# A change to a kernel

A Trainium2 kernel in raw Bass. Each change is traced through the code before it is run; then its result is given, and at the end why.

## The inputs

From the reference program:

~~~python
D_MODEL = 1024
BATCH = 1
SEQ = 1024
DEPTH = 1
DEC_BATCH = 1
DEC_SEQ = 64
PAST_LEN = 2048
CHUNK = 64
D_MIX = D_MODEL
POOL_WIDTH = D_MIX // 2
POOL_WINDOWS = (2, 4, 8, 16)
N_POOL_GROUPS = len(POOL_WINDOWS)
POOL_GROUP_W = POOL_WIDTH // N_POOL_GROUPS
POOL_HIST = max(POOL_WINDOWS) - 1
HEAD_DIM = 64
N_HEADS = (D_MIX - POOL_WIDTH) // HEAD_DIM
N_KV_HEADS = 2
GQ = N_HEADS // N_KV_HEADS
ATTN_WIDTH = N_HEADS * HEAD_DIM
KV_WIDTH = N_KV_HEADS * HEAD_DIM
IN_WIDTH = POOL_WIDTH + ATTN_WIDTH + 2 * KV_WIDTH
WINDOW = 128
PREV_CHUNKS = WINDOW // CHUNK
N_EXPERTS = 64
TOP_K = 6
N_EXPERT_GROUPS = 8
TOPK_GROUPS = 4
D_EXPERT = 256
D_SHARED = 256
ROUTED_SCALE = 2.5
EXPERT_BLOCK = 128
NORM_EPS = 1e-6
kernel_name = 'streaming_pool_swa_sink_moe'
_drawn_inputs = setup_inputs
def setup_inputs(seed: int = 0) -> dict:
    key = jax.random.key(seed)
    ks = jax.random.split(key, 24)
    def nrm(k, shape, scale):
        return jax.random.normal(k, shape, jnp.float32) * scale
    kv_rows = min(WINDOW, PAST_LEN)
    return {
        'x_prompt': nrm(ks[0], (BATCH, SEQ, D_MODEL), 1.0),
        'x_sample': nrm(ks[1], (DEC_BATCH, DEC_SEQ, D_MODEL), 1.0),
        'c_prompt': nrm(ks[2], (BATCH, D_MODEL), 1.0),
        'c_sample': nrm(ks[3], (DEC_BATCH, D_MODEL), 1.0),
        'state_pool': nrm(ks[4], (DEPTH, DEC_BATCH, POOL_HIST, POOL_WIDTH), 1.0),
        'cache_k': nrm(ks[5], (DEPTH, DEC_BATCH, kv_rows, N_KV_HEADS, HEAD_DIM), 1.0),
        'cache_v': nrm(ks[6], (DEPTH, DEC_BATCH, kv_rows, N_KV_HEADS, HEAD_DIM), 1.0),
        'w_ada': nrm(ks[7], (DEPTH, D_MODEL, 6 * D_MODEL), 0.5 * D_MODEL ** -0.5),
        'b_ada': nrm(ks[8], (DEPTH, 6 * D_MODEL), 0.02),
        'norm_gains': 1.0 + nrm(ks[9], (DEPTH, 4, D_MODEL), 0.05),
        'w_in': nrm(ks[10], (DEPTH, D_MODEL, IN_WIDTH), D_MODEL ** -0.5),
        'w_pool': nrm(ks[11], (DEPTH, N_POOL_GROUPS, POOL_GROUP_W, POOL_GROUP_W), POOL_GROUP_W ** -0.5),
        'pool_scale': 1.0 + nrm(ks[12], (DEPTH, POOL_WIDTH), 0.05),
        'attn_sinks': nrm(ks[13], (DEPTH, N_HEADS), 0.5),
        'w_out': nrm(ks[14], (DEPTH, D_MIX, D_MODEL), D_MIX ** -0.5),
        'w_router': nrm(ks[15], (DEPTH, D_MODEL, N_EXPERTS), D_MODEL ** -0.5),
        'router_bias': nrm(ks[16], (DEPTH, N_EXPERTS), 0.01),
        'w_gate': nrm(ks[17], (DEPTH, N_EXPERTS, D_MODEL, D_EXPERT), D_MODEL ** -0.5),
        'w_up': nrm(ks[18], (DEPTH, N_EXPERTS, D_MODEL, D_EXPERT), D_MODEL ** -0.5),
        'w_down': nrm(ks[19], (DEPTH, N_EXPERTS, D_EXPERT, D_MODEL), D_EXPERT ** -0.5),
        'ws_gate': nrm(ks[20], (DEPTH, D_MODEL, D_SHARED), D_MODEL ** -0.5),
        'ws_up': nrm(ks[21], (DEPTH, D_MODEL, D_SHARED), D_MODEL ** -0.5),
        'ws_down': nrm(ks[22], (DEPTH, D_SHARED, D_MODEL), D_SHARED ** -0.5),
    }
def setup_inputs(seed=0):
    import zlib
    import numpy as np
    out = dict(_drawn_inputs(seed))
    spreads = {}
    factors = {'attn_sinks': 8.0}
    for name, (base, spread) in spreads.items():
        noise = np.random.default_rng([zlib.crc32(name.encode()), seed]).standard_normal(out[name].shape)
        drawn = base * np.exp(spread * noise) if base else spread * noise
        out[name] = __import__('jax').numpy.asarray(drawn.astype(out[name].dtype))
    for name, factor in factors.items():
        out[name] = (out[name] * factor).astype(out[name].dtype)
    return out
~~~

## The kernel

This version passes the check below. Parts that the changes do not touch are left out, as marked.

~~~python
from contextlib import ExitStack
import concourse.bass as bass
from concourse import mybir
F32 = mybir.dt.float32
F32R = mybir.dt.float32r
BF16 = mybir.dt.bfloat16
I32 = mybir.dt.int32
U32 = mybir.dt.uint32
ALU = mybir.AluOpType
ACT = mybir.ActivationFunctionType
AX = mybir.AxisListType
P = 128
D = 1024
KD = D // P
SEQ, DEC = 1024, 64
N = SEQ + DEC
NT = -(-N // P)
ROWS = [min(P, N - P * t) for t in range(NT)]
CHUNK = 64
PW = 512
# ... lines 21 to 23 left out
HD = 64
# ... lines 25 to 29 left out
DE = 256
KF = DE // P
SCALE_R = 2.5
EPS = 1e-6
MAX_TILES = -(-(N * TOPK + NE * P) // P)
# ... lines 35 to 38 left out
RING = 4
# ... lines 40 to 43 left out
UL = HIST + SEQ + HIST + DEC
US = HIST + SEQ
KL = SEQ + WIN + DEC
BLOCKS = [(0, 512), (512, 512), (1024, DEC)]
CHUNKS = [(0, 0, 64, "v", -1), (64, 0, 128, "v", 0)]
for _c in range(2, SEQ // CHUNK):
    CHUNKS.append((64 * _c, 64 * (_c - 2), 192, "odd" if _c % 2 else "v", (_c - 2) // 2))
CHUNKS.append((SEQ, SEQ, 192, "v", SEQ // P))
def build(nc, x_prompt, x_sample, c_prompt, c_sample, state_pool, cache_k, cache_v, w_ada, b_ada,
# ... lines 53 to 55 left out
    with ExitStack() as ctx:
        def sb(name, shape, dt=F32):
            return ctx.enter_context(nc.sbuf_tensor(name, shape, dt))
        def sem(name):
            return ctx.enter_context(nc.semaphore(name))
        h2_rows = nc.dram_tensor("h2_rows", (N, D), F32, kind="Internal").ap()
        x1_rows = nc.dram_tensor("x1_rows", (N, D), F32, kind="Internal").ap()
        y_acc = nc.dram_tensor("y_acc", (N + P, D), F32, kind="Internal").ap()
        BIG, TR, XS, RW = RING * WSLOT, KD * N, NT * D, 4 * 2 * D
        arena = sb("arena", [P, BIG + TR + XS + RW])
        big = arena[:, 0:BIG]
        tr = arena[:, BIG:BIG + TR]
        xs = arena[:, BIG + TR:BIG + TR + XS]
# ... lines 69 to 80 left out
        mods = sb("mods", [P, 2 * KD, 2])
        a1 = sb("a1", [P, KD, 2])
        ident = sb("ident", [P, P])
# ... lines 84 to 93 left out
        ss = sb("ss", [P, NT])
        rstd = sb("rstd", [P, NT])
# ... lines 96 to 113 left out
        hT = tr[:, :].rearrange("p (k n) -> p k n", k=KD)
        def tr_at(at, n):
            return tr[:, at:at + n]
        xg = [tr_at(0, D), tr_at(D, D)]
        yw = [tr_at(2 * D, D), tr_at(3 * D, D)]
        oh = tr_at(4 * D, NT * P // 2).bitcast(BF16).rearrange("p (t s) -> p t s", t=NT)
        sg = tr_at(5 * D, DE)
        act_m = tr_at(5 * D + DE, DE)
        def f32r_tiles(name, where, k):
            return f32r_at(name, where, k * P)[:, :].rearrange("p (k n) -> p k n", k=k)
        xTh, xTl = f32r_tiles("xTh", BIG + 6 * D, KD), f32r_tiles("xTl", BIG + 7 * D, KD)
        aT = nc.alloc_sbuf_tensor_at("aT", [P, DE], F32, offset=SBUF_AT + 4 * (BIG + 5 * D + 2 * DE))[:, :]\
            .rearrange("p (k n) -> p k n", k=KF)
        def at(a, n):
# ... lines 128 to 134 stand in the diff
        wo = at(WSLOT, KD * D).rearrange("p (k n) -> p k n", k=KD)
        vat = WSLOT + KD * INW
        vt = at(vat, 10 * KV).rearrange("p (t n) -> p t n", n=KV)
        sF = WSLOT + KD * D
        tmpf = at(sF, D)
        junkf = at(sF + D, D)
        h2p = [at(sF + 2 * D, D), at(sF + 3 * D, D)]
        assert sF + 4 * D <= 3 * WSLOT and vat + 10 * KV <= 3 * WSLOT and NJ * N + KL <= WSLOT
        u = at(3 * WSLOT, NG * UL).rearrange("p (g n) -> p g n", g=NG)
        vodd = at(3 * WSLOT + NG * UL, 8 * KV).rearrange("p (t n) -> p t n", n=KV)
        assert NG * UL + 8 * KV <= WSLOT
        wpool = at(vat + 10 * KV, NG * P).rearrange("p (g n) -> p g n", g=NG)
# ... lines 147 to 151 left out
        def g_buf(n):
            at_g[0] += n
            assert at_g[0] <= WSLOT - 2 * D
            return at(at_g[0] - n, n)
        shy = [g_buf(D), g_buf(D)]
        sgs, ups, acts = g_buf(DE), g_buf(DE), g_buf(DE)
        actTs = g_buf(KF * P).rearrange("p (k n) -> p k n", k=KF)
        def x1_t(t):
            return at(WSLOT + D * t, D)
        def y_t(t):
            return at((3 * WSLOT + D * t) % BIG, D)
        def xf(t):
# ... lines 164 to 169 stand in the diff
        def s_buf(n):
            at_s[0] += n
            assert at_s[0] <= NT * D
            return xs[:, at_s[0] - n:at_s[0]]
        piece = [s_buf(D) for _ in range(PIECES)]
        acc = [s_buf(D), s_buf(D)]
        brow, grow = s_buf(D), s_buf(D)
        stin, ckin, stg = s_buf(PW)[0:HIST, :], s_buf(KV), s_buf(P)[0:100, :]
        at_s[0] = 0
        probs = [s_buf(768).rearrange("p (j n) -> p j n", j=NJ) for _ in range(3)]
# ... lines 180 to 208 left out
        ps = ctx.enter_context(nc.psum_tensor("ps", [P, 8, 512], F32))
        def bank(b):
            return ps[:, b, :]
        def pair(b):
            return ps[:, b:b + 2, :].rearrange("p b n -> p (b n)")
# ... lines 214 to 220 left out
        mrow_s = sem("mrow_s")
        mcol_mm = sem("mcol_mm")
        x_in = [sem(f"x_in{t}") for t in range(NT)]
# ... lines 224 to 227 left out
        sil_s = sem("sil_s")
        ada_mm = sem("ada_mm")
        mods_s = sem("mods_s")
        row_mm = sem("row_mm")
        row_s = sem("row_s")
        dchain = sem("dchain")
        achain = sem("achain")
        pchain = sem("pchain")
        ss_s = sem("ss_s")
        ms_s = sem("ms_s")
        sq_s = sem("sq_s")
        rstd_s = sem("rstd_s")
        xn_s = sem("xn_s")
# ... lines 241 to 246 stand in the diff
        proj_mm = sem("proj_mm")
        ev_s = sem("ev_s")
        outs_mm = sem("outs_mm")
        outs_ev = sem("outs_ev")
        stored = sem("stored")
        outs_st = sem("outs_st")
        pool_st = sem("pool_st")
        wpool_s = sem("wpool_s")
        dstep = sem("dstep")
        pool_turn = sem("pool_turn")
        pooled = sem("pooled")
# ... lines 258 to 331 left out
            def link(ins):
                n[0] += 1
                ins.then_inc(s, 1)
                eng.wait_ge(s, n[0])
            return link
        def rows_of(prompt, sample, t):
            return prompt[0, P * t:P * (t + 1), :] if t < SEQ // P else sample[0, :, :]
# ... lines 339 to 346 left out
        N_U = len(groups)
        for g in range(3):
            groups.append(("v", g, 0, 0))
        N_V = len(groups)
# ... lines 351 to 359 left out
        ROWS_AT = [6, N_U, N_V + 3, N_V + 9]
        def evac_group(eng, n, kind, c, a, n_):
            src = bank(n % 4)
            def copy(out, in_):
                return eng.activation(out, in_, ACT.Copy)
            if kind == "v":
                if c < 2:
                    return copy(vt[:, 4 * c:4 * c + 4, :], src.rearrange("p (t n) -> p t n", t=4))
                return copy(vt[0:DEC, 9, :], src[0:DEC, 0:KV])
            if kind == "pool":
                out, sc = hT[:, c, a:a + n_], colv[:, 96 + c:97 + c]
                return eng.activation(out, src[:, 0:n_], ACT.Copy, scale=sc)
            if c < NG:
                to = HIST + a if a < SEQ else US + HIST
                return copy(u[:, c, to:to + n_], src[:, 0:n_])
            if c < 8:
                return copy(q[:, a // CHUNK:(a + n_) // CHUNK, c - 4, :],
                            src[:, 0:n_].rearrange("p (c n) -> p c n", n=CHUNK))
# ... lines 378 to 383 stand in the diff
            return lor[:, bass.ds(((e + 1) & (RING - 1)) * WSLOT + m * MAT, n * MAT)]
        def hi_of(e, m, n=1):
            if m == 2:
                return hi_dn[:, bass.ds((e & (HIS - 1)) * WSLOT, MAT)]
            return hi_gu[:, bass.ds((e & (HIS - 1)) * WSLOT + m * MAT, n * MAT)]
        def split_rest(eng, e, m):
            return eng.tensor_tensor(lo_of(e, m), raw_of(e, m), hi_of(e, m).bitcast(F32), ALU.subtract)
        def raw_at(m, s):
            return raw[m][:, s * WSLOT:s * WSLOT + MAT]
        def sh_raw(m):
# ... lines 394 to 411 left out
            for odd in range(2):
                with eng.If((last & 1) == odd):
                    step(last, odd)
        block = ctx.enter_context(nc.Block())
        @block.sync
        def _(sp):
            sp.dma_start(stg[0:48, :], b_ada[0].rearrange("(r n) -> r n", n=P)).then_inc(small_in, 16)
            sp.dma_start(stg[48:80, :], norm_gains[0].rearrange("g (r n) -> (g r) n", n=P)).then_inc(small_in, 16)
            sp.dma_start(stg[80:88, :], c_prompt[0].rearrange("(r n) -> r n", n=P)).then_inc(small_in, 16)
            sp.dma_start(stg[88:96, :], c_sample[0].rearrange("(r n) -> r n", n=P)).then_inc(small_in, 16)
# ... lines 422 to 438 stand in the diff
                sp.dma_start(brow, b_ada[0:1, D * v:D * (v + 1)].to_broadcast([P, D])).then_inc(bg_in, 16)
                if gain_row is not None:
                    sp.dma_start(grow, norm_gains[0, gain_row:gain_row + 1, :].to_broadcast([P, D])).then_inc(bg_in, 16)
                for k in range(KD):
                    m = KD * i + k
                    if m >= PIECES:
                        sp.wait_ge(acc_s, 2 * (m - PIECES + 1))
                    sp.dma_start(piece[m % PIECES], ada_view[:, k, D * v:D * (v + 1)]).then_inc(piece_in[m % PIECES], 16)
            sp.wait_ge(ev_s, N_V)
            sp.dma_start(vodd[0:64, 0:8, :], vt[64:128, 0:8, :]).then_inc(vodd_s, 16)
# ... lines 449 to 453 left out
            for h in range(2):
                src = w_out[0, PW + 256 * h:PW + 256 * (h + 1)].rearrange("(j d) n -> d j n", d=HD)
                sp.dma_start(wo[64 * h:64 * h + 64, NG:NG + NJ, :], src).then_inc(w_out_s, 16)
            def load_gate_up(g, s):
                for m, v in enumerate((gate_v, up_v)):
                    src = v.rearrange("(g s) p n -> s g p n", s=RING)[s, bass.ds(g, 1)].rearrange("a p n -> (a p) n")
                    sp.dma_start(raw_at(m, (s + 1) % RING), src).then_inc(gu_slot[s], 16)
            def load_down(g, s):
                src = down_v.rearrange("(g s) p k n -> s g p k n", s=RING)[s, bass.ds(g, 1)].rearrange("a p k n -> (a p) k n")
                sp.dma_start(raw_at(2, (s + 1) % RING).rearrange("p (k n) -> p k n", k=KF), src).then_inc(dn_slot[s], 16)
# ... lines 464 to 468 left out
            for t in range(3):
                sp.dma_start(xf(t)[0:ROWS[t], :], rows_of(x_prompt, x_sample, t)).then_inc(x_in[t], 16)
# ... lines 471 to 473 left out
            for t in range(NT):
                sp.wait_ge(x1_s, t + 1)
                sp.dma_start(x1_rows[P * t:P * t + ROWS[t], :], xf(t)[0:ROWS[t], :]).then_inc(x1_st[t % 3], 16)
                if 1 <= t < NT - 2:
                    u_ = t + 2
                    sp.wait_ge(x1_st[u_ % 3], 16 * (u_ // 3))
                    sp.wait_ge(h2a_s, t)
                    sp.dma_start(xf(u_)[0:ROWS[u_], :], rows_of(x_prompt, x_sample, u_)).then_inc(x_in[u_], 16)
# ... lines 482 to 539 left out
            for t in range(NT):
                sp.wait_ge(fin_s[t % 2], t // 2 + 1)
                sp.dma_start(rows_of(y_prompt, y_sample, t), x1_t(t)[0:ROWS[t], :]).then_inc(stored, 16)
# ... lines 543 to 545 left out
        def _(pool):
# ... lines 547 to 556 left out
            for r in (0, P // 2):
                pool.dma_start(y_acc[N + r:N + r + P // 2, :], x_prompt[0, r:r + P // 2, :]).then_inc(added, 16)
            link(pool.memset(ident[:, :], 0.0))
            pool.affine_select(out=ident[:, :], in_=ident[:, :], compare_op=ALU.not_equal, fill=1.0, base=0,
# ... lines 561 to 569 left out
            pool.iota(padcol[:, :], [[0, 1]], base=N + 1, channel_multiplier=1, **low)
# ... lines 571 to 578 left out
            pool.wait_ge(ada_mm, 4)
# ... lines 580 to 582 left out
            def sh_x(t):
                r = slice(0, ROWS[t])
                pool.wait_ge(xh_s, t + 1)
                rest(Xl[t % 2][:, :, r], hT[:, :, P * t:P * t + ROWS[t]], Xh[t % 2][:, :, r]).then_inc(xl_s, 1)
            for t in range(NT):
                r, c = slice(0, ROWS[t]), t // (SEQ // P)
                if t == NT - 1:
                    sh_x(0)
                pool.wait_ge(x_in[t], 32)
                pool.wait_ge(res_s, t + 1)
                pool.tensor_tensor(xf(t)[r, :], xf(t)[r, :], tmpf[r, :], ALU.add).then_inc(x1_s, 1)
# ... lines 594 to 597 left out
                pool.tensor_tensor(h2p[t % 2][r, :].rearrange("p (k q) -> p q k", k=KD),
                                   junkf[r, :].rearrange("p (q k) -> p q k", k=KD),
                                   rowsb[r, 2, c, :].rearrange("p (q k) -> p q k", k=KD), ALU.add).then_inc(h2_s, 1)
# ... lines 601 to 603 left out
            def sh_act(t):
                r = slice(0, ROWS[t])
# ... lines 606 to 608 left out
            for t in range(NT):
                r = slice(0, ROWS[t])
# ... lines 611 to 615 left out
                pool.tensor_tensor(acts[r, :], sgs[r, :], ups[r, :], ALU.mult).then_inc(sha_s, 1)
# ... lines 617 to 623 left out
            gather_bound, add_bound = pool.to_reg(N - 1), pool.to_reg(N + P - 1)
# ... lines 625 to 630 left out
            def scatter_add(i, b):
# ... lines 632 to 634 left out
                pool.indirect_dma_start(out=y_acc, out_offset=bass.IndirectOffsetOnAxis(ap=idxs[b][:, 0:1], axis=0),
                                        in_=yw[b], in_offset=None, bounds_check=add_bound,
                                        compute_op=ALU.add).then_inc(added, 16)
# ... lines 638 to 651 left out
                gather(i + AHEAD, 1 - odd)
                scatter_add(i - 1, 1 - odd)
            tiles(pool, tile, last)
            last_tile(pool, last, scatter_add)
            for t in range(0, NT, 2):
                r = slice(0, ROWS[t])
                pool.wait_ge(fin_g, t + 1)
                pool.tensor_tensor(x1_t(t)[r, :], x1_t(t)[r, :], y_t(t)[r, :], ALU.add).then_inc(fin_s[0], 1)
        @block.scalar
        def _(act):
            link = chained(act, achain)
# ... lines 663 to 699 stand in the diff
                if n == N_PROJ - 1:
                    act.wait_ge(outs_mm, 2)
                    act.wait_ge(row_s, 8)
                    act.activation(outst_p[:, 0, :], bank(4)[0:HIST, :], ACT.Copy)
                    act.activation(outst_p[:, 1, :], bank(5)[0:HIST, :], ACT.Copy)
                    act.activation(outst_k[:, 0, :], bank(6)[:, 0:KV], ACT.Copy)
                    act.activation(outst_k[0:DEC, 1, :], bank(6)[0:DEC, KV:2 * KV], ACT.Copy).then_inc(outs_ev, 1)
                    act.wait_ge(outs_ev, 1)
                    act.dma_start(pool_p[0, 0], outst_p[:, 0, :]).then_inc(outs_st, 16)
                    act.dma_start(pool_s[0, 0], outst_p[:, 1, :]).then_inc(outs_st, 16)
                    act.dma_start(k_p[0, 0].rearrange("s h d -> s (h d)"), outst_k[:, 0, :]).then_inc(outs_st, 16)
                    act.dma_start(k_s[0, 0, DEC:WIN].rearrange("s h d -> s (h d)"), outst_k[0:DEC, 1, :]).then_inc(outs_st, 16)
            def exps(n):
# ... lines 713 to 717 left out
                for j in range(NJ):
                    src = ps[:, 2 * (n % 2) + j // 2, 192 * (j % 2):192 * (j % 2) + nk]
                    ins = act.activation(probs[b][:, j, 0:nk], src, ACT.Exp, bias=small[:, b, 1, j:j + 1],
                                         scale=HD ** -0.5, accum_out=small[:, b, 4, j:j + 1])
                ins.then_inc(ex_s, 1)
            def copy_pta(n):
# ... lines 724 to 727 left out
                if nk >= 128:
                    act.activation(pta[n % 2], bank(4).rearrange("p (j n) -> p j n", j=NJ), ACT.Copy).then_inc(pta_s, 1)
                else:
                    act.sem_inc(pta_s, 1)
            def copy_o(n):
                act.wait_ge(pv_mm, n + 1)
                qc = CHUNKS[n][0]
                act.activation(hT[:, NG:NG + NJ, qc:qc + CHUNK],
                               bank(6 + n % 2)[:, 0:NJ * CHUNK].rearrange("p (j n) -> p j n", j=NJ), ACT.Copy).then_inc(o_s, 1)
# ... lines 737 to 743 left out
            def h2t_copy(t):
                act.wait_ge(h2t_mm, t + 1)
                act.activation(hT[:, :, P * t:P * t + ROWS[t]],
                               pair(4).rearrange("p (k n) -> p k n", k=KD)[:, :, 0:ROWS[t]], ACT.Copy).then_inc(h2t_s, 1)
            def round_x(t):
                r = slice(0, ROWS[t])
# ... lines 750 to 752 left out
                act.activation(Xh[t % 2][:, :, r], hT[:, :, P * t:P * t + ROWS[t]], ACT.Copy).then_inc(xh_s, 1)
            for t in range(NT):
                r = slice(0, ROWS[t])
# ... lines 756 to 760 left out
                act.activation(junkf[r, :], pair(2 * (t % 2))[r, :], ACT.Square, accum_out=ss1[r, t:t + 1]).then_inc(ssm_s, 1)
                if t >= 1:
                    h2t_copy(t - 1)
                if 3 <= t < 6:
                    act.wait_ge(wsh_s, 48)
                    act.activation(sh_hi(t - 3), sh_raw(t - 3), ACT.Copy).then_inc(wsh_hi, 1)
# ... lines 767 to 769 left out
                act.activation(junkf[r, :], xf(t)[r, :], ACT.Square, accum_out=ss2[r, t:t + 1]).then_inc(ssx_s, 1)
# ... lines 771 to 773 left out
            def round_gate_up(e):
                act.wait_ge(gu_ready, e + 1)
                for m in range(2):
                    act.activation(hi_of(e, m), raw_of(e, m), ACT.Copy).then_inc(round_gu, 1)
            def sh_silu(t):
                r = slice(0, ROWS[t])
# ... lines 780 to 783 left out
                act.activation(ups[r, :], bank(2)[r, DE:2 * DE], ACT.Copy).then_inc(shs_s, 1)
            def sh_tail(t):
                r = slice(0, ROWS[t])
# ... lines 787 to 789 left out
                act.activation(shy[t % 2][r, :], pair(0)[r, :], ACT.Copy).then_inc(shy_s, 1)
            def at_copy(t):
                r = slice(0, ROWS[t])
                act.wait_ge(sht_mm, t + 1)
                src = bank(3)[:, 0:DE].rearrange("p (k n) -> p k n", k=KF)[:, :, r]
                act.activation(actTs[:, :, r], src, ACT.Copy)
                act.activation(aTsh[:, :, r], src, ACT.Copy).then_inc(ath_s, 1)
# ... lines 797 to 802 left out
            act.wait_ge(misc_ev, 3)
# ... lines 804 to 822 left out
            def xt_copy(i):
                act.wait_ge(xt_mm, i + 1)
                act.activation(xTh, pair(0).rearrange("p (k n) -> p k n", k=KD), ACT.Copy).then_inc(xt_s, 1)
# ... lines 826 to 828 left out
            def at_copy(i):
                act.wait_ge(at_mm, i + 1)
                act.activation(aT, bank(5)[:, 0:DE].rearrange("p (k n) -> p k n", k=KF), ACT.Copy).then_inc(at_s, 1)
            def y_of(i, b):
                act.wait_ge(slot_col, i + 1)
                act.wait_ge(dn_mm, i + 1)
                act.activation(yw[b], pair(2), ACT.Copy, scale=wcol[b][:, 0:1]).then_inc(yw_s, 1)
            act.wait_ge(tables, 1)
            act.wait_ge(shd_mm, NT)
            xt_copy(0)
            round_gate_up(1)
            silu_of(0)
            xt_copy(1)
# ... lines 842 to 844 left out
            def tile(i, odd):
# ... lines 846 to 848 left out
                xt_copy(i + 1)
# ... lines 850 to 854 left out
            for g, (t0, t1) in enumerate(LAST_GROUPS):
                for t in range(t0, t1):
                    r = slice(0, ROWS[t])
                    act.wait_ge(y_in[t], 32)
                    ins = act.activation(pair(4)[r, :], y_t(t)[r, :], ACT.Square, accum_out=ss3[r, t:t + 1])
# ... lines 860 to 866 left out
        def _(dve):
# ... lines 868 to 870 left out
            dve.memset(ss2[:, :], 1.0)
            dve.memset(ss[:, :], 1.0).then_inc(ms_s, 1)
            dve.wait_ge(stg_t, 1)
            dve.tensor_copy(colv[:, :], bank(7)[:, 0:100]).then_inc(colv_s, 1)
            dve.wait_ge(const_pool, 2)
            link(dve.reciprocal(rec[:, :], rec[:, :]))
            def mean_eps(s):
                return dve.tensor_scalar(s, s, 1.0 / D, EPS, ALU.mult, ALU.add)
            def rms_of_three(g):
                dve.wait_ge(ss_s, g + 1)
# ... lines 881 to 905 stand in the diff
            def pooling():
                dve.wait_ge(ev_s, N_U)
                dve.wait_ge(outs_mm, 1)
                dve.wait_ge(uz_s, 1)
                for g, w in enumerate(WINDOWS):
                    cur, s = u[:, g, :], 1
                    for b in range(g + 1):
                        nxt, lo = sums[b % 2], 2 * s - 1
                        link(dve.tensor_tensor(nxt[:, lo:UL], cur[:, lo:UL], cur[:, lo - s:UL - s], ALU.add))
                        cur, s = nxt, 2 * s
                    first = slice(HIST, HIST + w - 1)
                    link(dve.tensor_tensor(fix[:, 0:w - 1], cur[:, first], rec[:, 0:w - 1], ALU.mult))
                    link(dve.tensor_tensor(fix[:, 0:w - 1], fix[:, 0:w - 1], u[:, g, first], ALU.subtract))
                    link(dve.scalar_tensor_tensor(u[:, g, HIST:UL], cur[:, HIST:UL], 1.0 / w, u[:, g, HIST:UL],
                                                  ALU.mult, ALU.subtract))
                    dve.tensor_copy(u[:, g, first], fix[:, 0:w - 1]).then_inc(pooled, 1)
                    dve.wait_ge(pooled, g + 1)
            for i, (_, kind, gain_row) in enumerate(VECS):
                for k in range(KD):
                    m = KD * i + k
                    dve.wait_ge(piece_in[m % PIECES], 16 * (m // PIECES + 1))
                    for c in range(2):
                        if k == 0:
                            dve.tensor_scalar(acc[c], piece[m % PIECES], sil[:, k, c:c + 1], None, ALU.mult).then_inc(acc_s, 1)
                        else:
                            dve.wait_ge(acc_s, 2 * m + c - 1)
                            dve.scalar_tensor_tensor(acc[c], piece[m % PIECES], sil[:, k, c:c + 1], acc[c],
                                                     ALU.mult, ALU.add).then_inc(acc_s, 1)
                dve.wait_ge(bg_in, 16 * sum(1 + (g is not None) for _, _, g in VECS[:i + 1]))
                dve.wait_ge(row_mm, i + 1)
                for c in range(2):
                    row = rowsb[:, kind, c, :]
                    link(dve.tensor_tensor(row, pair(6 if c == 0 else 4), brow, ALU.add))
                    if kind == 1:
                        dve.scalar_tensor_tensor(row, row, 1.0, grow, ALU.add, ALU.mult).then_inc(row_s, 1)
                    elif gain_row is not None:
                        dve.tensor_tensor(row, row, grow, ALU.mult).then_inc(row_s, 1)
# ... lines 943 to 945 left out
            def maxima(n):
# ... lines 947 to 953 left out
                link(dve.scalar_tensor_tensor(v[:, 0, :], v[:, 0, :], HD ** -0.5, sink[:, :], ALU.mult, ALU.max))
                link(dve.tensor_scalar(v[:, 1, :], v[:, 0, :], -1.0, None, ALU.mult))
                dve.tensor_tensor(v[:, 2, :], sink[:, :], v[:, 1, :], ALU.add).then_inc(mx_s, 1)
            def normalise(n):
# ... lines 958 to 960 left out
                link(dve.tensor_tensor(v[:, 5, :], v[:, 3, :], v[:, 4, :], ALU.add))
                link(dve.reciprocal(v[:, 6, :], v[:, 5, :]))
                dve.tensor_tensor(probs[b][:, :, 0:nk], probs[b][:, :, 0:nk],
                                  v[:, 6, :].unsqueeze(2).to_broadcast([P, NJ, nk]), ALU.mult).then_inc(pr_s, 1)
# ... lines 965 to 981 left out
            for t in range(NT):
                r, c = slice(0, ROWS[t]), t // (SEQ // P)
# ... lines 984 to 987 left out
                dve.scalar_tensor_tensor(tmpf[r, :], pair(2 * (t % 2))[r, :], r1[r, t:t + 1], rowsb[r, 0, c, :],
                                         ALU.mult, ALU.mult).then_inc(res_s, 1)
# ... lines 990 to 993 left out
                dve.scalar_tensor_tensor(junkf[r, :], xf(t)[r, :], r2[r, t:t + 1], rowsb[r, 1, c, :],
                                         ALU.mult, ALU.mult).then_inc(h2a_s, 1)
# ... lines 996 to 1001 left out
            dve.memset(score[:, 8, :], 0.0).then_inc(misc_ev, 2)
            dve.wait_ge(score_s, 1)
            bias9 = rbias[:, :].unsqueeze(1).to_broadcast([P, NT, NE])
            link(dve.tensor_tensor(sel, score, bias9, ALU.add))
# ... lines 1006 to 1009 left out
            link(dve.tensor_tensor(gs[:, :, :], g8[:, :, :, 0], g8[:, :, :, 1], ALU.add))
# ... lines 1011 to 1017 left out
            link(dve.tensor_tensor(equal, equal, lower8[:, :, :].unsqueeze(1).to_broadcast([P, NT, EG, EG]), ALU.mult))
            link(dve.tensor_tensor(above, above, equal, ALU.add))
            link(dve.tensor_reduce(gm[:, :, :], above, AX.X, ALU.add))
            link(dve.tensor_scalar(gm[:, :, :], gm[:, :, :], TOPG - 0.5, -1.0, ALU.is_lt, ALU.add))
            link(dve.tensor_scalar(gm[:, :, :], gm[:, :, :], 3.0e38, None, ALU.mult))
            link(dve.tensor_tensor(sel.rearrange("p t (g e) -> p t g e", g=EG), sel.rearrange("p t (g e) -> p t g e", g=EG),
                                   gm[:, :, :].unsqueeze(3).to_broadcast([P, NT, EG, 8]), ALU.add))
# ... lines 1025 to 1034 left out
            link(dve.tensor_reduce(mask, hit, AX.X, ALU.add))
# ... lines 1036 to 1038 left out
            link(dve.tensor_tensor(wn, mask, score, ALU.mult))
            link(dve.tensor_reduce(den[:, :], wn, AX.X, ALU.add))
            link(dve.memset(den[DEC:P, NT - 1:NT], 1.0))
            link(dve.reciprocal(den[:, :], den[:, :]))
            link(dve.scalar_tensor_tensor(wn, wn, SCALE_R, den[:, :].unsqueeze(2).to_broadcast([P, NT, NE]),
                                          ALU.mult, ALU.mult))
# ... lines 1045 to 1049 left out
            link(dve.tensor_scalar(wp[:, :, :, 1], mask, 0.0, prow[:, 0:1], ALU.mult, ALU.add))
# ... lines 1051 to 1053 left out
            for j in range(1, NT):
                link(dve.scalar_tensor_tensor(ntl[:, :], cnt[:, :], float(P * j), ntl[:, :], ALU.is_gt, ALU.add))
            link(dve.tensor_tensor_scan(tend[:, :], ones[:, 0:NE], ntl[:, :], 0.0, ALU.mult, ALU.add))
            link(dve.tensor_tensor(tst[:, :], tend[:, :], ntl[:, :], ALU.subtract))
            link(dve.tensor_scalar(tst[:, :], tst[:, :], float(P), 1.0, ALU.mult, ALU.add))
            start9 = tst[:, :].unsqueeze(1).to_broadcast([P, NT, NE])
            dve.tensor_tensor(sel[:, 0:8, :], bank(6).rearrange("p (t e) -> p t e", e=NE), start9[:, 0:8, :], ALU.add)
            link(dve.tensor_tensor(sel[:, 8:9, :], bank(7)[:, 0:NE].unsqueeze(1), start9[:, 8:9, :], ALU.add))
            link(dve.tensor_tensor(pos.rearrange("p e t -> p t e"), sel, mask, ALU.mult))
            dve.tensor_scalar(lasti[:, :], tend[0:1, :], -1.0, None, ALU.add)
            link(dve.tensor_scalar(cnt, tend[:, :], float(P), None, ALU.mult))
            ef = score[0:1, 0:4, :].rearrange("p t e -> p (t e)")[:, 0:TAB]
            step = NT * NE * TOPK // NE
            for a in range(0, TAB, step):
# ... lines 1068 to 1071 left out
                link(dve.tensor_reduce(ef[:, a:a + m], past, AX.X, ALU.add))
# ... lines 1073 to 1076 left out
            link(dve.tensor_scalar(rtmp[0:1, TAB:2 * TAB], ef, float(NE - 1), 1.0, ALU.is_lt, ALU.add))
            dve.tensor_tensor(ftab[:, :], first, rtmp[0:1, TAB:2 * TAB], ALU.mult)
# ... lines 1079 to 1087 left out
            def slots(i, b, first=False):
# ... lines 1089 to 1092 left out
                dve.tensor_reduce(sl[:, 0:1], s[:, 0:2], AX.X, ALU.add)
                dve.tensor_reduce(wtab[:, bass.ds(i, 1)], s[:, 2:5], AX.X, ALU.add).then_inc(dstep, 1)
                dve.wait_ge(dstep, 2 * i + 1)
                dve.tensor_scalar(sl[:, 1:2], sl[:, 0:1], 0.0, padcol[:, 0:1], ALU.is_equal, ALU.mult).then_inc(dstep, 1)
                dve.wait_ge(dstep, 2 * i + 2)
                dve.scalar_tensor_tensor(itab[:, bass.ds(i, 1)], sl[:, 0:1], -1.0, sl[:, 1:2], ALU.add, ALU.add)
                dve.scalar_tensor_tensor(idxg[b][:, 0:1], sl[:, 0:1], -1.0, sl[:, 1:2], ALU.add, ALU.add).then_inc(idx_s, 1)
            def act_of(i):
                dve.wait_ge(silu_s, i + 1)
                dve.tensor_tensor(act_m, sg, bank(4)[:, DE:2 * DE], ALU.mult).then_inc(act_s, 1)
# ... lines 1103 to 1108 left out
            def xt_rest(i):
                dve.wait_ge(xt_s, i + 1)
                dve.tensor_tensor(xTl, pair(0).rearrange("p (k n) -> p k n", k=KD), xTh.bitcast(F32), ALU.subtract)\
# ... lines 1112 to 1149 left out
            for g, (t0, t1) in enumerate(LAST_GROUPS):
# ... lines 1151 to 1154 left out
                for t in range(t0, t1):
                    r, c = slice(0, ROWS[t]), t // (SEQ // P)
                    dve.scalar_tensor_tensor(y_t(t)[r, :], y_t(t)[r, :], r3[r, t:t + 1], rowsb[r, 3, c, :],
                                             ALU.mult, ALU.mult).then_inc(fin_g, 1)
                    if t % 2:
                        dve.wait_ge(fin_g, t + 1)
                        dve.tensor_tensor(x1_t(t)[r, :], x1_t(t)[r, :], y_t(t)[r, :], ALU.add).then_inc(fin_s[t % 2], 1)
        @block.tensor
        def _(pe):
            pe.wait_ge(const_pool, 1)
            pe.wait_ge(small_in, 16 * 5)
            pe.transpose(bank(7)[:, 0:100], stg[:, :], ident[0:100, 0:100]).then_inc(stg_t, 1)
            def transposes(t):
# ... lines 1168 to 1193 stand in the diff
            def ada_rows(i):
                pe.wait_ge(acc_s, 2 * KD * (i + 1))
                if i >= 1:
                    pe.wait_ge(row_s, 2 * i)
                for c in range(2):
                    for half in range(2):
                        ins = pe.matmul(bank((6 if c == 0 else 4) + half), ones[:, :], acc[c][:, 512 * half:512 * (half + 1)],
# ... lines 1201 to 1215 stand in the diff
                    pe.wait_ge(ev_s, n - 3)
# ... lines 1217 to 1222 stand in the diff
                        o = out[0:ROWS[t], P * (t % 4):P * (t % 4) + KV]
                        for k in range(KD):
                            ins = pe.matmul(o, hT[:, k, P * t:P * t + ROWS[t]], w1[:, k, INW - KV:INW],
                                            start=(k == 0), stop=(k == KD - 1))
                else:
                    pe.wait_ge(pooled, c + 1)
                    pe.wait_ge(wpool_s, 16)
                    o = HIST + a if a < SEQ else US + HIST
                    ins = pe.matmul(out[:, 0:n_], wpool[:, c, :], u[:, c, o:o + n_], start=True, stop=True)
                ins.then_inc(proj_mm, 1)
                if n == LAST_U:
                    pe.wait_ge(ev_s, N_U)
                    pe.wait_ge(row_s, 8)
                    for g in range(NG):
                        pe.transpose(bank(4)[0:HIST, P * g:P * (g + 1)], u[:, g, US - HIST:US], ident[:, :])
                        ins = pe.transpose(bank(5)[0:HIST, P * g:P * (g + 1)], u[:, g, UL - HIST:UL], ident[:, :])
                    ins.then_inc(outs_mm, 1)
                if n == N_PROJ - 1:
                    pe.wait_ge(ev_s, N_PROJ)
                    pe.transpose(bank(6)[:, 0:KV], kT[:, SEQ - WIN:SEQ], ident[:, :])
                    pe.transpose(bank(6)[0:DEC, KV:2 * KV], kT[:, SEQ + WIN:KL], ident[:, :]).then_inc(outs_mm, 1)
            def scores(n):
# ... lines 1245 to 1247 left out
                for c in range(2):
                    for h in range(2):
                        r = slice(64 * h, 64 * h + 64)
# ... lines 1251 to 1253 left out
            def prob_t(n):
# ... lines 1255 to 1259 left out
                for j in range(NJ):
                    if nk >= 128:
                        ins = pe.transpose(bank(4)[:, P * j:P * (j + 1)], probs[b][:, j, 0:128], ident[:, :])
                    if nk % 128:
                        ins = pe.transpose(bank(5)[0:64, P * j:P * (j + 1)], probs[b][:, j, nk - 64:nk], ident[:, :])
                ins.then_inc(pt_mm, 1)
            def pv(n):
# ... lines 1267 to 1272 left out
                if nk >= 128:
                    for h in range(2):
                        r = slice(64 * h, 64 * h + 64)
                        ins = pe.matmul(bank(6 + b)[r, 0:NJ * CHUNK], v[:, tile, r], pta[b][:, 2 * h:2 * h + 2, :],
                                        start=True, stop=(nk == 128))
                if nk % 128:
                    for h in range(2):
                        r = slice(64 * h, 64 * h + 64)
# ... lines 1281 to 1295 left out
            def mix(t):
                if t >= 2:
                    pe.wait_ge(res_s, t - 1)
                for half in range(2):
                    for k in range(KD):
                        ins = pe.matmul(bank(2 * (t % 2) + half)[0:ROWS[t], :], hT[:, k, P * t:P * t + ROWS[t]],
                                        wo[:, k, 512 * half:512 * half + 512], start=(k == 0), stop=(k == KD - 1))
                ins.then_inc(mix_mm, 1)
            def h2_t(t):
                r = slice(0, ROWS[t])
# ... lines 1306 to 1308 left out
                for k in range(KD):
                    ins = pe.transpose(pair(4)[:, P * k:P * k + ROWS[t]], h2p[t % 2][r, P * k:P * (k + 1)], ident[r, r])
                ins.then_inc(h2t_mm, 1)
            def logits(t):
                pe.wait_ge(h2t_s, t + 1)
                out = bank(6 + t // 8)[0:ROWS[t], NE * (t % 8):NE * (t % 8 + 1)]
                for k in range(KD):
                    ins = pe.matmul(out, hT[:, k, P * t:P * t + ROWS[t]], wrt[:, k, :], start=(k == 0), stop=(k == KD - 1))
# ... lines 1317 to 1333 left out
            def swiglu_out(b, ah, al, wh, wl):
                for half in range(2):
                    c = slice(512 * half, 512 * half + 512)
# ... lines 1337 to 1351 left out
            def sh_t(t):
                r = slice(0, ROWS[t])
# ... lines 1354 to 1356 left out
                for k in range(KF):
                    ins = pe.transpose(bank(3)[:, P * k:P * k + ROWS[t]], acts[r, P * k:P * (k + 1)], ident[r, r])
# ... lines 1359 to 1390 left out
            def x_t(i, b):
                pe.wait_ge(gathered[b], 8 * (i - b) + 16)
                for k in range(KD):
                    ins = pe.transpose(pair(0)[:, P * k:P * (k + 1)], xg[b][:, P * k:P * (k + 1)], ident[:, :])
# ... lines 1395 to 1399 left out
            def act_t(i):
                pe.wait_ge(act_s, i + 1)
                for k in range(KF):
                    ins = pe.transpose(bank(5)[:, P * k:P * (k + 1)], act_m[:, P * k:P * (k + 1)], ident[:, :])
# ... lines 1404 to 1436 left out
_INS = ["x_prompt", "x_sample", "c_prompt", "c_sample", "state_pool", "cache_k", "cache_v", "w_ada", "b_ada",
        "norm_gains", "w_in", "w_pool", "pool_scale", "attn_sinks", "w_out", "w_router", "router_bias",
        "w_gate", "w_up", "w_down", "ws_gate", "ws_up", "ws_down"]
_OUTS = [(1, SEQ, D), (1, DEC, D), (1, 1, HIST, PW), (1, 1, WIN, 2, HD), (1, 1, WIN, 2, HD),
         (1, 1, HIST, PW), (1, 1, WIN, 2, HD), (1, 1, WIN, 2, HD)]
def kernel(**inputs):
# ... lines 1443 to 1456 left out
    for i, shape in enumerate(_OUTS):
# ... lines 1458 to 1461 left out
~~~

## The check

Each version is built for the chip and then run in the instruction-level simulator with its race detector on. The run must end, and the outputs must be finite and agree with the reference within bounds. A version can fail by a data race, a semaphore race, a deadlock, NaN or inf, wrong values, a read of memory that it has not written, or a refusal by the build. The simulator fills memory that was never written with NaN and refuses most reads of bytes that still belong to an earlier tile. The race detector takes semaphore waits and drains, with what follows from them, as order. Queue order serves between TensorE's matmuls and transposes, except in the row-tile case below; on another engine it does not order a compute instruction's write after an earlier compute instruction's read, whatever the distance. It also counts as data races, when nothing orders them, two engines on one PSUM bank and 32-partition quadrant, reads included; two matmuls from different row tiles of one tiling mode into one bank and quadrant; and two Pool instructions in which different Q7 cores both read or both write the same 16 partitions, the cores being counted from each operand's start partition. A wait on an engine's compute instruction covers its earlier compute instructions. Most reads of SBUF or PSUM bytes last written under another tensor's name are refused, padding included.

## Change 1, to the kernel above

~~~diff
--- before.py
+++ after.py
@@ -128,7 +128,7 @@
             return big[:, a:a + n]
         ada = [a_.rearrange("p (k n) -> p k n", k=KD) for a_ in
                (at(0, KD * 512), at(WSLOT + KD * INW, KD * 512), at(WSLOT + KD * INW + KD * 512, KD * 512),
-                tr_at(0, KD * 512))]
+                xs[:, 0:KD * 512])]
         q = at(0, NJ * N).rearrange("p (c j n) -> p c j n", j=NJ, n=CHUNK)
         kT = at(NJ * N, KL)
         w1 = at(WSLOT, KD * INW).rearrange("p (k n) -> p k n", k=KD)
@@ -164,6 +164,7 @@
             return xs[:, WSLOT + D * (t % 3):WSLOT + D * (t % 3 + 1)]
         assert WSLOT + 3 * D <= XS
         xb = [rowsb[:, 1 + b // 2, b % 2, :] for b in range(6)]
+        xb += [at(KD * 512, D), at(KD * 512 + D, D), xs[:, KD * 512:KD * 512 + D]]
         rowsb_flat = rowsb[:, :, :, :].rearrange("p a c n -> p (a c n)")
         mrow = rowsb_flat[0:2, 0:2 * D]
         at_s = [0]
@@ -241,6 +242,8 @@
         ht_mm = sem("ht_mm")
         ht_s = sem("ht_s")
         hta_s = sem("hta_s")
+        hmd_s = sem("hmd_s")
+        hma_s = sem("hma_s")
         misc_mm = sem("misc_mm")
         misc_ev = sem("misc_ev")
         uz_s = sem("uz_s")
@@ -378,6 +381,9 @@
             to = a if a < SEQ else SEQ + WIN
             return copy(kT[:, to:to + n_], src[:, 0:n_])
         NCH = len(CHUNKS)
+        ACT_TILES, DVE_K = (5, 7), 5
+        def xt_ps(t):
+            return pair(4 + 2 * (t % 2)).rearrange("p (k n) -> p k n", k=KD)
         def raw_of(e, m):
             return raw[m][:, bass.ds(((e + 1) & (RING - 1)) * WSLOT, MAT)]
         def lo_of(e, m, n=1):
@@ -422,17 +428,16 @@
             sp.dma_start(stg[96:100, :], pool_scale[0].rearrange("(r n) -> r n", n=P)).then_inc(small_in, 16)
             for b in range(4):
                 sp.dma_start(ada[b], ada_view[:, :, 512 * b:512 * (b + 1)]).then_inc(ada_in[b], 16)
-            for t in range(6):
+            for t in range(NT):
                 sp.dma_start(xb[t][0:ROWS[t], :], rows_of(x_prompt, x_sample, t)).then_inc(x_in[t], 16)
             w_in_v = w_in[0].rearrange("(k p) n -> p k n", p=P)
             sp.dma_start(w1[:, :, 0:PW], w_in_v[:, :, 0:PW]).then_inc(w_in_s[0], 16)
             sp.dma_start(w1[:, :, INW - KV:INW], w_in_v[:, :, INW - KV:INW]).then_inc(w_in_s[1], 16)
             sp.dma_start(w1[:, :, PW:INW - KV], w_in_v[:, :, PW:INW - KV]).then_inc(w_in_s[2], 16)
-            for t in range(6, NT):
-                sp.wait_ge(ht_mm, t - 5)
-                sp.dma_start(xb[t - 6][0:ROWS[t], :], rows_of(x_prompt, x_sample, t)).then_inc(x_in[t], 16)
             sp.dma_start(wpool, w_pool[0].rearrange("g c d -> c g d")).then_inc(wpool_s, 16)
             sp.dma_start(vt[:, 8, :], cache_v[0, 0].rearrange("s h d -> s (h d)")).then_inc(vodd_s, 16)
+            sp.wait_ge(ada_mm, 4)
+            sp.wait_ge(rstd_s, 3)
             for i, (v, kind, gain_row) in enumerate(VECS):
                 if i >= 1:
                     sp.wait_ge(row_s, 2 * i)
@@ -663,37 +668,44 @@
             act.wait_ge(colv_s, 1)
             act.activation(sil[:, :, :].rearrange("p k c -> p c k"), colv[:, 80:96].rearrange("p (c k) -> p c k", c=2),
                            ACT.Silu).then_inc(sil_s, 1)
-            def modulate(t):
-                c = t // (SEQ // P)
-                act.wait_ge(ht_mm, t + 1)
-                for k in range(KD // 2, KD):
-                    ins = act.activation(hT[:, k, P * t:P * t + ROWS[t]], pair(2 * (t % 2))[:, P * k:P * k + ROWS[t]],
-                                         ACT.Identity, scale=a1[:, k, c:c + 1], bias=mods[:, k, c:c + 1])
-                ins.then_inc(hta_s, 1)
-            act.wait_ge(ms_s, 1)
-            for g in range(3):
-                three = range(3 * g, 3 * g + 3)
-                for t in three:
+            def row_copy(b):
+                act.wait_ge(ada_mm, b + 1)
+                act.activation(mrow[:, 512 * b:512 * (b + 1)], bank(b)[0:2, :], ACT.Copy).then_inc(mrow_s, 1)
+            def squares(g):
+                for t in range(3 * g, 3 * g + 3):
                     r = slice(0, ROWS[t])
                     act.wait_ge(x_in[t], 16)
-                    ins = act.activation(pair(4)[r, :], xb[t % 6][r, :], ACT.Square, accum_out=ss[r, t:t + 1])
+                    ins = act.activation(brow[r, :], xb[t][r, :], ACT.Square, accum_out=ss[r, t:t + 1])
                     if t < 3 * g + 2:
                         link(ins)
                     else:
                         ins.then_inc(ss_s, 1)
+            def roots(g):
                 act.wait_ge(ms_s, g + 2)
                 act.activation(rstd[:, 3 * g:3 * g + 3], ss[:, 3 * g:3 * g + 3], ACT.Sqrt).then_inc(sq_s, 1)
-                act.wait_ge(rstd_s, g + 1)
-                for t in three:
-                    r = slice(0, ROWS[t])
-                    act.activation(xb[t % 6][r, :], xb[t % 6][r, :], ACT.Copy, scale=rstd[r, t:t + 1]).then_inc(xn_s, 1)
-                if g == 0:
-                    for b in range(4):
-                        act.wait_ge(ada_mm, b + 1)
-                        act.activation(mrow[:, 512 * b:512 * (b + 1)], bank(b)[0:2, :], ACT.Copy).then_inc(mrow_s, 1)
-                    act.wait_ge(mods_s, 1)
-                for t in three:
-                    modulate(t)
+            row_copy(0)
+            row_copy(1)
+            act.wait_ge(ms_s, 1)
+            squares(0)
+            roots(0)
+            row_copy(2)
+            act.wait_ge(sq_s, 1)
+            squares(1)
+            roots(1)
+            act.wait_ge(sq_s, 2)
+            squares(2)
+            row_copy(3)
+            roots(2)
+            for t in ACT_TILES:
+                act.wait_ge(ht_mm, t + 1)
+                act.activation(hT[:, :, P * t:P * (t + 1)], xt_ps(t), ACT.Copy).then_inc(hta_s, 1)
+            act.wait_ge(mods_s, 1)
+            act.wait_ge(ht_s, NT - len(ACT_TILES))
+            act.wait_ge(hta_s, len(ACT_TILES))
+            for k in range(DVE_K, KD):
+                for c, n in enumerate((slice(0, SEQ), slice(SEQ, N))):
+                    ins = act.activation(hT[:, k, n], hT[:, k, n], ACT.Identity, scale=a1[:, k, c:c + 1], bias=mods[:, k, c:c + 1])
+                ins.then_inc(hma_s, 1)
             for n, (kind, c, a, n_) in enumerate(groups):
                 act.wait_ge(proj_mm, n + 1)
                 evac_group(act, n, kind, c, a, n_).then_inc(ev_s, 1)
@@ -881,25 +893,36 @@
                 mean_eps(ss[:, 3 * g:3 * g + 3]).then_inc(ms_s, 1)
                 dve.wait_ge(sq_s, g + 1)
                 dve.reciprocal(rstd[:, 3 * g:3 * g + 3], rstd[:, 3 * g:3 * g + 3]).then_inc(rstd_s, 1)
+                dve.wait_ge(rstd_s, g + 1)
+                for t in range(3 * g, 3 * g + 3):
+                    r = slice(0, ROWS[t])
+                    dve.tensor_scalar(xb[t][r, :], xb[t][r, :], rstd[r, t:t + 1], None, ALU.mult).then_inc(xn_s, 1)
+            def xt_copy(t):
+                dve.wait_ge(ht_mm, t + 1)
+                dve.tensor_copy(hT[:, :, P * t:P * t + ROWS[t]], xt_ps(t)[:, :, 0:ROWS[t]]).then_inc(ht_s, 1)
             rms_of_three(0)
+            for t in range(3):
+                xt_copy(t)
+            rms_of_three(1)
+            for t in (3, 4):
+                xt_copy(t)
+            rms_of_three(2)
+            xt_copy(6)
             dve.wait_ge(mcol_mm, 1)
             dve.wait_ge(colv_s, 1)
-            link(dve.tensor_tensor(mods[:, :, :], bank(6)[:, 0:4 * KD].rearrange("p (r c) -> p r c", c=2),
+            link(dve.tensor_tensor(mods[:, :, :], bank(0)[:, 0:4 * KD].rearrange("p (r c) -> p r c", c=2),
                                    colv[:, 0:2 * KD].unsqueeze(2).to_broadcast([P, 2 * KD, 2]), ALU.add))
             dve.scalar_tensor_tensor(a1[:, :, :], mods[:, KD:2 * KD, :], 1.0,
                                      colv[:, 48:48 + KD].unsqueeze(2).to_broadcast([P, KD, 2]), ALU.add, ALU.mult)\
                 .then_inc(mods_s, 1)
+            xt_copy(NT - 1)
             dve.wait_ge(mods_s, 1)
-            for t in range(NT):
-                c = t // (SEQ // P)
-                if t in (3, 6):
-                    rms_of_three(t // 3)
-                dve.wait_ge(ht_mm, t + 1)
-                src = pair(2 * (t % 2))
-                for k in range(KD // 2):
-                    ins = dve.tensor_scalar(hT[:, k, P * t:P * t + ROWS[t]], src[:, P * k:P * k + ROWS[t]],
-                                            a1[:, k, c:c + 1], mods[:, k, c:c + 1], ALU.mult, ALU.add)
-                ins.then_inc(ht_s, 1)
+            dve.wait_ge(ht_s, NT - len(ACT_TILES))
+            dve.wait_ge(hta_s, len(ACT_TILES))
+            for k in range(DVE_K):
+                for c, n in enumerate((slice(0, SEQ), slice(SEQ, N))):
+                    ins = dve.tensor_scalar(hT[:, k, n], hT[:, k, n], a1[:, k, c:c + 1], mods[:, k, c:c + 1], ALU.mult, ALU.add)
+                ins.then_inc(hmd_s, 1)
             dve.wait_ge(misc_mm, 1)
             dve.tensor_copy(u[:, :, US:US + HIST], bank(4)[:, 0:NG * HIST].rearrange("p (g n) -> p g n", g=NG))
             dve.tensor_copy(kT[:, SEQ:SEQ + WIN], bank(5)[:, 0:WIN]).then_inc(misc_ev, 1)
@@ -1168,26 +1191,32 @@
                 r = slice(0, ROWS[t])
                 pe.wait_ge(xn_s, t + 1)
                 if t >= 2:
-                    pe.wait_ge(ht_s, t - 1)
-                    pe.wait_ge(hta_s, t - 1)
+                    pe.wait_ge(ht_s, sum(u_ not in ACT_TILES for u_ in range(t - 1)))
+                    pe.wait_ge(hta_s, sum(u_ in ACT_TILES for u_ in range(t - 1)))
                 for k in range(KD):
-                    ins = pe.transpose(pair(2 * (t % 2))[:, P * k:P * k + ROWS[t]], xb[t % 6][r, P * k:P * (k + 1)],
-                                       ident[r, r])
+                    ins = pe.transpose(xt_ps(t)[:, k, 0:ROWS[t]], xb[t][r, P * k:P * (k + 1)], ident[r, r])
                 ins.then_inc(ht_mm, 1)
-            pe.wait_ge(sil_s, 1)
-            for b in range(4):
+            def ada_block(b):
                 pe.wait_ge(ada_in[b], 16)
                 for k in range(KD):
                     ins = pe.matmul(bank(b)[0:2, :], sil[:, k, :], ada[b][:, k, :], start=(k == 0), stop=(k == KD - 1))
                 ins.then_inc(ada_mm, 1)
+            pe.wait_ge(sil_s, 1)
+            for b in range(3):
+                ada_block(b)
+            for t in range(3):
+                transposes(t)
+            ada_block(3)
+            transposes(3)
+            transposes(4)
             pe.wait_ge(mrow_s, 4)
             for r_ in range(2 * KD):
-                ins = pe.transpose(bank(6)[:, 2 * r_:2 * r_ + 2], mrow[:, P * r_:P * (r_ + 1)], ident[0:2, 0:2])
+                ins = pe.transpose(bank(0)[:, 2 * r_:2 * r_ + 2], mrow[:, P * r_:P * (r_ + 1)], ident[0:2, 0:2])
             ins.then_inc(mcol_mm, 1)
-            for t in range(NT):
+            for t in range(5, NT):
                 transposes(t)
             pe.wait_ge(misc_in, 16 * 6)
-            pe.wait_ge(rstd_s, 3)
+            pe.wait_ge(ht_s, NT - len(ACT_TILES))
             for g in range(NG):
                 pe.transpose(bank(4)[:, HIST * g:HIST * (g + 1)], stin[:, P * g:P * (g + 1)], ident[0:HIST, 0:HIST])
             pe.transpose(bank(5)[:, 0:WIN], ckin[:, :], ident[:, :]).then_inc(misc_mm, 1)
@@ -1201,15 +1230,13 @@
                                         start=True, stop=True)
                 ins.then_inc(row_mm, 1)
             pe.wait_ge(w_in_s[0], 16)
-            pe.wait_ge(misc_ev, 1)
             for n, (kind, c, a, n_) in enumerate(groups):
-                if n == 0:
-                    pe.wait_ge(ht_s, NT)
-                    pe.wait_ge(hta_s, NT)
                 if n == N_U:
                     pe.wait_ge(w_in_s[1], 16)
                 if n == N_V:
                     pe.wait_ge(w_in_s[2], 16)
+                if n == ROWS_AT[0]:
+                    pe.wait_ge(misc_ev, 1)
                 if n in ROWS_AT:
                     ada_rows(ROWS_AT.index(n))
                 if n >= 4:
@@ -1217,6 +1244,11 @@
                 out = bank(n % 4)
                 if kind == "ct":
                     for k in range(KD):
+                        if n == 0:
+                            if k < DVE_K:
+                                pe.wait_ge(hmd_s, k + 1)
+                            else:
+                                pe.wait_ge(hma_s, k - DVE_K + 1)
                         ins = pe.matmul(out[:, 0:n_], w1[:, k, P * c:P * (c + 1)], hT[:, k, a:a + n_], start=(k == 0), stop=(k == KD - 1))
                 elif kind == "v":
                     for t in range(4 * c, min(4 * c + 4, NT)):
~~~

### Trace

**Step 1. The diff, hunk by hunk.**
- `ada[3]` moves from `tr_at(0, KD * 512)` to `xs[:, 0:KD * 512]`.
- `xb` gains three entries: two in `big` at 4096 and 5120, one in `xs` at 4096.
- New semaphores `hmd_s` and `hma_s`; new `ACT_TILES`, `DVE_K` and `xt_ps` (pairs 4 and 6).
- SP: all nine `xb` loads come first. The loop for tiles 6 to 8 with its `sp.wait_ge(ht_mm, t - 5)` goes. `wait_ge(ada_mm, 4)` and `wait_ge(rstd_s, 3)` are added before the VECS loop.
- ACT: row copies are interleaved with squares (scratch is now `brow`) and roots; raw copies of tiles 5 and 7; in-place modulation of k 5 to 7.
- DVE: scaling of `xb`, raw copies of the other seven tiles, `mods` from bank 0, modulation of k 0 to 4.
- PE: banks for transposes, the interleaving with ada blocks, and `mcol` into bank 0; the misc wait becomes `ht_s`.
- PE: projection waits become per-k for n = 0; `misc_ev` moves to group 6.

**Step 2. Addresses.** D_MODEL 1024 and D_EXPERT 256 give matrices of 2048 words, and three per slot suggest WSLOT = 6144. `assert WSLOT + 3 * D <= XS` with XS = 9216 allows exactly that. With IN_WIDTH 1280, `w1` covers 6144 to 16384. `vat = WSLOT + KD * INW` is 16384. `ada[1]` is `at(WSLOT + KD*INW, KD*512)`, thus 16384 to 20480, and `ada[2]` is 20480 to 24576, the end of BIG. `xb[6]` and `xb[7]` take 4096 to 6144, after `ada[0]` and before `w1`. No overlap among the initial loads there.

**Step 3. `xs` layout.** The `s_buf` list needs PIECES·1024 + 4·1024 + 768 words within 9216, so PIECES is at most 4. With 4: pieces 0 to 4096, `acc` to 6144, `brow` 6144 to 7168. `ada[3]` sits on the pieces, `xb[8]` on `acc[0]`. Do the VECS loads overwrite a live `ada[3]`? `sp.wait_ge(ada_mm, 4)` stands before that loop. Does the `brow` load meet ACT's squares? `rstd_s` 3 follows `sq_s` 3, after `squares(2)`. Does DVE write `acc[0]` under PE's read of `xb[8]`? DVE passes `xt_copy(NT - 1)`, hence `ht_mm` 9, before its VECS loop. These three close on printed waits.

**Step 4. The removed SP block and the waits that went with it.** Before, SP ran `sp.wait_ge(ht_mm, t - 5)` for t = 6, 7, 8, values 1 to 3. PE issued all four ada blocks before its first `transposes`, so `ht_mm >= 1` also meant that every read of `ada[0..3]` was over, and the loads that filled them. After that came:
`sp.dma_start(wpool, ...)` and `sp.dma_start(vt[:, 8, :], ...)`.
What do these write? `wpool = at(vat + 10 * KV, NG * P)`: with KV = 128 and NG = 4, words 17664 to 18176. `vt[:, 8, :]`: 16384 + 1024, words 17408 to 17536. Both lie inside `ada[1]` (16384 to 20480), at k = 2 and 3 of its eight rows of 512.

**Step 5. What orders them now?** SP's stream in the new version: small loads, four `ada` loads, nine `xb` loads, three `w1` loads, then `wpool`, then `vt[:, 8, :]`, then
`sp.wait_ge(ada_mm, 4)`.
The hunk prints this stretch whole, from the `pool_scale` load to the VECS loop, and holds no wait before the two DMAs. The new `ada_mm` wait comes after them and protects only the pieces. SP does not wait on `ada_in[1]` either. So the `wpool` write is unordered against two earlier accesses: the `ada[1]` load, also issued from SP, and PE's matmuls `ada[b][:, k, :]` for b = 1, k = 2 and 3. The Trainium skill's DMA page states that two DMAs through one engine or queue are not ordered, and that only the completion semaphore orders them. Queue order therefore gives no cover.

**Step 6. Could another wait cover it indirectly?** An order would need SP to have observed something at or after `ada_mm` 2. Its printed stream in this hunk has no wait at all before the DMAs, and the four small loads printed ahead of it have none. Even an unseen earlier wait cannot help, since the `ada[1]` load itself is issued inside this hunk. The race holds on every schedule, whatever the timing: accesses to the same arena bytes with no path between them. If the DMA landed early, `ada[1]` would hold wrong weights too, but the missing order is reported first.

**Step 7. Remaining places: PSUM.** `transposes(1)` writes banks 6 and 7; DVE's read of bank 7 into `colv` precedes `colv_s`, then `sil_s`, which PE waits on before ada blocks. `mcol` into bank 0 waits `mrow_s` 4, after ACT's reads. Tile t reuses its pair after tile t−2: for t = 8 the sums ask `ht_s` 6 and `hta_s` 1, covering tiles 0 to 6. Misc transposes into banks 4 and 5 wait `ht_s` 7, which includes tile 8. Bank 0 at n = 0: `hmd_s` 1 follows DVE's read for `mods`. All close.

**Step 8. Deadlock.** PE's blocks 0 to 2 need only loads and `sil_s`. ACT then does row copies 0 and 1, squares 0, roots 0; DVE scales tiles 0 to 2; PE transposes them and runs block 3. ACT's `row_copy(3)` needs `ada_mm` 4, reached without it. Transposes 3 and 4 need `roots(1)`, which comes earlier on ACT. `mrow_s` 4 frees `mcol`; transpose 5 needs `xn_s` 6, already due from `rms_of_three(1)`; transpose 7 needs `ht_s` 5 and `hta_s` 1. DVE's `xt_copy(6)` needs `ht_mm` 7. No cycle.

**Step 9. Modulation.** DVE and ACT take disjoint k after `ht_s` 7 and `hta_s` 2, with `mods_s` waited. At n = 0 PE waits each k in turn; later groups come after on PE. DVE's write of `kT[:, SEQ:SEQ + WIN]`, on `xb[7]`, comes after `ht_mm` 9. Sound.

**Step 10. Weighing.** One fault stands, and it is certain: the deleted `ht_mm` waits were the only thing that kept the `wpool` and `vt[:, 8, :]` loads off `ada[1]`, and the replacement wait sits below them. The forecast is a data race in the SBUF arena between the `wpool` DMA and the `ada[1]` load or the matmuls that read it.

Verdict before the run: it fails with a data race (chance of passing: 4 in 100).

### Result

The version failed with a data race.

~~~text
RaceCondition: Single-core race (core 0)
WRITE(arena) without proper synchronization with prior op WRITE(arena) that updates ada_in1 to 16, but this WRITE only waited on ada_in1 >= 0. Both are SDMA packets (numbered per (queue, engine) ring, over the whole run, in the order their producers registered them): prior is packets on HWDGE queue of SP (qSPDynamicHW) engines 0,1,2,3,4,5,6,7,8,9,10,11,12,13,14,15 (#6 on engine 0); current is packets on HWDGE queue of SP (qSPDynamicHW) engines 0,1,2,3,4,5,6,7,8,9,10,11,12,13,14,15 (#21 on engine 0): same ring (engine 0), but no packet from #6 up to (not including) #21 carries DMB or WB, and a  [cut]
Prior Instruction I-73 :  SP DMACopy out=[dt.float32@arena_set+16384:[[50688, 128], [512, 8], [1, 512]]] in=[dt.float32@in_w_ada_dram_set+512:[[6144, 128], [786432, 8], [1, 512]]] queue=qSPDynamicHW mode=Copy oob_is_err=True cce_op=AluOpType.bypass single_packet=False ant_dge_precooked=True  update:S[ada_in1]+=16
Current Instruction I-88 :  SP DMACopy out=[dt.float32@arena_set+17664:[[50688, 128], [128, 4], [1, 128]]] in=[dt.float32@in_w_pool_dram_set:[[128, 128], [16384, 4], [1, 128]]] queue=qSPDynamicHW mode=Copy oob_is_err=True cce_op=AluOpType.bypass single_packet=False ant_dge_precooked=True  update:S[wpool_s]+=16
~~~

## Trying a fix

Step 5 found it: I-88 loads `wpool` at arena+17664 inside the `ada[1]` range I-73 filled at arena+16384, with `ada_in1` waited only to 0; the message is cut. SP needs `ada_mm >= 2` before `wpool`, covering load, block-1 matmuls and the following `vt[:, 8, :]` load.

~~~diff
--- before.py
+++ after.py
@@ -435,4 +435,5 @@
             sp.dma_start(w1[:, :, INW - KV:INW], w_in_v[:, :, INW - KV:INW]).then_inc(w_in_s[1], 16)
             sp.dma_start(w1[:, :, PW:INW - KV], w_in_v[:, :, PW:INW - KV]).then_inc(w_in_s[2], 16)
+            sp.wait_ge(ada_mm, 2)
             sp.dma_start(wpool, w_pool[0].rearrange("g c d -> c g d")).then_inc(wpool_s, 16)
             sp.dma_start(vt[:, 8, :], cache_v[0, 0].rearrange("s h d -> s (h d)")).then_inc(vodd_s, 16)
~~~

Count 2 of `ada_mm` comes after PE waited for `ada_in[1]` and finished block 1, so both small loads follow every access to `ada[1]`. Blocks 0 and 1 need only `sil_s` and loads issued earlier, so no cycle arises. The pieces keep their wait for 4. The remaining risk is a second fault hidden behind the first, likely in a left-out line that still relies on the old scratch places or on a removed wait. Chance of passing: 84 in 100.

The patched version passed the check.

The pass confirms that `ada_mm` 2 above both DMAs orders them after the `ada[1]` load and block 1's matmuls, and that no fault hidden behind the first shows in the simulator; the patched version was not run on a chip. It cures the fault and leaves the rest of the change intact. It gives up only the freedom to issue the `wpool` and `vt[:, 8, :]` loads before block 1 ends.

## Why change 1 failed

The rule is the one that step 5 takes from the Trainium skill's DMA page: a shared queue does not order two writes, and the completion semaphore does. Before the change, `sp.wait_ge(ht_mm, t - 5)` stood above both DMAs, and PE ran all four ada blocks before any `transposes`. A chip is exposed too: `wpool` could replace weights before the matmuls read them, or be overwritten by the `ada[1]` load.

The trace in hindsight. Steps 4 and 5 decided it, and both hold: the deleted `ht_mm` waits, the address overlap and the order of SP's stream.

Steps 2 and 3 rested on values from left-out lines: WSLOT = 6144 was inferred and PIECES = 4 taken from an upper bound. The message's offsets and row length fit the inferred addresses; PIECES = 4 stays unconfirmed. The patched version, which differs from the failing one only by one added wait, supports steps 7 to 9 in the simulator: no deadlock, PSUM conflict or modulation fault was met there.

To carry over. When a change deletes a load loop together with its waits, list every later DMA on that queue that relied on them, compare its byte range with the buffers still loading or being read, and check that the replacement wait stands above it, since queue order does not order two DMAs' writes.
